# A change to a kernel

A Trainium2 kernel in raw Bass. Each change is traced through the code before it is run; then its result is given, and at the end why.

## The inputs

From the reference program:

~~~python
D_MODEL = 1024
BATCH = 1
SEQ = 256
DEPTH = 2
CHUNK = 64
N_MIXERS = 2
POOL_WINDOWS = (2, 4, 8, 16)
N_POOL_GROUPS = len(POOL_WINDOWS)
POOL_GROUP_DIM = D_MODEL // N_POOL_GROUPS
HEAD_DIM = 64
N_HEADS = D_MODEL // HEAD_DIM
Q_BLOCK = 128
D_FF_DENSE = ((8 * D_MODEL // 3 + 127) // 128) * 128
N_EXPERTS = 8
TOP_K = 2
D_FF_EXPERT = 7 * D_MODEL // 2
RMS_EPS = 1e-6
N_POOL_LAYERS = (DEPTH + 1) // 2
N_ATTN_LAYERS = DEPTH // 2
N_DENSE_LAYERS = (DEPTH + 1) // 2
N_MOE_LAYERS = DEPTH // 2
NEG_INF = -1e30
kernel_name = "hybrid_pool_fox_moe_trunk"
_drawn_inputs = setup_inputs
def setup_inputs(seed: int = 0) -> dict:
    key = jax.random.key(seed)
    ks = jax.random.split(key, 16)
    D, H = D_MODEL, N_HEADS
    def nrm(k, shape, fan_in):
        return jax.random.normal(k, shape, jnp.float32) * (fan_in ** -0.5)
    x = jax.random.normal(ks[0], (BATCH, SEQ, D), jnp.float32)
    norm_g = 1.0 + 0.05 * jax.random.normal(ks[1], (DEPTH, 4, D), jnp.float32)
    pool_w = nrm(ks[2], (N_POOL_LAYERS, N_POOL_GROUPS, POOL_GROUP_DIM, POOL_GROUP_DIM), POOL_GROUP_DIM)
    pool_scale = 1.0 + 0.1 * jax.random.normal(ks[3], (N_POOL_LAYERS, D), jnp.float32)
    attn_w_in = nrm(ks[4], (N_ATTN_LAYERS, D, 3 * D + H), D)
    attn_b_f = 3.0 + 0.5 * jax.random.normal(ks[5], (N_ATTN_LAYERS, H), jnp.float32)
    attn_w_out = nrm(ks[6], (N_ATTN_LAYERS, D, D), D)
    ffn_w_gate = nrm(ks[7], (N_DENSE_LAYERS, D, D_FF_DENSE), D)
    ffn_w_up = nrm(ks[8], (N_DENSE_LAYERS, D, D_FF_DENSE), D)
    ffn_w_down = nrm(ks[9], (N_DENSE_LAYERS, D_FF_DENSE, D), D_FF_DENSE)
    moe_w_router = nrm(ks[10], (N_MOE_LAYERS, D, N_EXPERTS), D)
    moe_w_gate = nrm(ks[11], (N_MOE_LAYERS, N_EXPERTS, D, D_FF_EXPERT), D)
    moe_w_up = nrm(ks[12], (N_MOE_LAYERS, N_EXPERTS, D, D_FF_EXPERT), D)
    moe_w_down = nrm(ks[13], (N_MOE_LAYERS, N_EXPERTS, D_FF_EXPERT, D), D_FF_EXPERT)
    return {"x": x, "norm_g": norm_g, "pool_w": pool_w, "pool_scale": pool_scale,
            "attn_w_in": attn_w_in, "attn_b_f": attn_b_f, "attn_w_out": attn_w_out,
            "ffn_w_gate": ffn_w_gate, "ffn_w_up": ffn_w_up, "ffn_w_down": ffn_w_down,
            "moe_w_router": moe_w_router, "moe_w_gate": moe_w_gate,
            "moe_w_up": moe_w_up, "moe_w_down": moe_w_down}
def setup_inputs(seed=0):
    import zlib
    import numpy as np
    out = dict(_drawn_inputs(seed))
    spreads = {}
    factors = {}
    for name, (base, spread) in spreads.items():
        noise = np.random.default_rng([zlib.crc32(name.encode()), seed]).standard_normal(out[name].shape)
        drawn = base * np.exp(spread * noise) if base else spread * noise
        out[name] = __import__('jax').numpy.asarray(drawn.astype(out[name].dtype))
    for name, factor in factors.items():
        out[name] = (out[name] * factor).astype(out[name].dtype)
    return out
~~~

## The kernel

This version passes the check below. Parts that the changes do not touch are left out, as marked.

~~~python
from contextlib import ExitStack
import numpy as np
import concourse.bass as bass
from concourse import mybir
P = 128
D = 1024
KB = D // P
T = 256
TB = T // P
HALF = 512
POOL_WINDOWS = (2, 4, 8, 16)
POOL_G = len(POOL_WINDOWS)
H = 16
HD = D // H
LO_ROW = 64
F_DENSE = 2816
FG = 256
N_FG = F_DENSE // FG
E = 8
# ... lines 20 to 24 left out
RAW_SLOTS = 10
# ... lines 26 to 29 left out
QK_U0 = V_U0 + 4
OUT_U0 = QK_U0 + H // 2
MOE_U0 = OUT_U0 + 4
# ... lines 33 to 43 left out
C_IDENT = 0
C_ONES = 128
C_TRIS = 256
C_MASK = 384
# ... lines 48 to 54 stand in the diff
    n = 1
    for tb in range(TB):
        for i, to in enumerate((sel, sel2)):
            ops.tensor_scalar(to[:, tb, :], iota, gpos[:, tb, i:i + 1], None, ALU.is_equal).then_inc(chain, 1)
            n += 1
    eng.wait_ge(chain, before + n)
    for tb in range(TB):
        ops.tensor_tensor(gsel[:, tb, :], sel[:, tb, :], gate[:, tb, 0:1].to_broadcast([P, P]),
                          ALU.mult).then_inc(chain, 1)
        n += 1
    eng.wait_ge(chain, before + n)
    ops.tensor_tensor(sel[:, :, :], sel[:, :, :], sel2[:, :, :], ALU.add).then_inc(ready, 1)
    eng.wait_ge(ready, ready_count)
    for tb in range(TB):
# ... lines 69 to 76 left out
def trunk(nc, x_d, norm_g, pool_w, pool_scale, w_in, b_f, w_out, ffn_gate, ffn_up, ffn_down,
# ... lines 78 to 85 left out
    with ExitStack() as ctx:
        def sb(name, shape, dt=f32):
            return ctx.enter_context(nc.sbuf_tensor(name, shape, dt))
        def sem(name):
            return ctx.enter_context(nc.semaphore(name))
# ... lines 91 to 95 left out
        xn = sb("xn", [P, TB, D])
        h_hi = sb("h_hi", [P, KB, T], f32r)
        h_lo = sb("h_lo", [P, KB, T], f32r)
# ... lines 99 to 106 left out
        consts = sb("consts", [P, C_ALL])
        sums = sb("sums", [P, 8, TB, 2])
        root_t = sb("root_t", [P, 5, TB])
        rstd = sb("rstd", [P, 8, TB])
        silu = sb("silu", [P, HALF])
# ... lines 112 to 116 left out
        ctab = sb("ctab", [P, 12, E])
        ahead = sb("ahead", [P, E, E])
        prod = sb("prod", [P, TB, 2, E])
# ... lines 120 to 125 stand in the diff
        with ExitStack() as attn:
            def sa(name, shape, dt=f32):
                return attn.enter_context(nc.sbuf_tensor(name, shape, dt))
            qk = sa("qk", [P, 2 * T])
            logit = sa("logit", [P, 2, 3 * P])
            pT = sa("pT", [P, 2, 3 * P])
            fz = sa("fz", [H, T])
# ... lines 133 to 137 left out
            nmx = sa("nmx", [P, H // 2, 4])
            den = sa("den", [P, H // 2, 4])
            rden = sa("rden", [P, H // 2, 4])
# ... lines 141 to 146 stand in the diff
        gselT = sb("gselT", [P, T])
        sel2 = sb("sel2", [P, TB, P])
        lg = sb("lg", [P, TB, E])
# ... lines 150 to 172 left out
        bank = [ctx.enter_context(nc.psum_tensor(f"bank{i}", [P, HALF], f32)) for i in range(8)]
        ident = consts[:, C_IDENT:C_IDENT + P]
# ... lines 175 to 178 left out
        unit_used = sem("unit_used")
# ... lines 180 to 188 left out
        gain_in = [sem("gain_in0"), sem("gain_in1")]
        out_in = sem("out_in")
# ... lines 191 to 196 stand in the diff
        y0_psum = sem("y0_psum")
        y_done = sem("y_done")
        scale_in = sem("scale_in")
        yg_done = sem("yg_done")
        x_done = sem("x_done")
        silu_done = sem("silu_done")
        act_done = sem("act_done")
        aT_psum = sem("aT_psum")
# ... lines 205 to 213 left out
        v_done = sem("v_done")
        q_done = sem("q_done")
        k_done = sem("k_done")
        s_psum = sem("s_psum")
# ... lines 218 to 255 left out
        def moe_landed(p, j):
            s, places = moe_slot(j), [moe_slot(i) for i in range(ROUND_UNITS)]
            here = 16 * places.count(s)
            before = on_slot[s] if s < RAW_SLOTS else 0
# ... lines 260 to 268 left out
        def u_gate(g):
            return FFN_U0 + (0 if g == 0 else 3 * g - 1 + 0)
        def u_up(g):
            return u_gate(g) + 1
# ... lines 273 to 292 left out
        def sq_at(n, tb):
            if n == 0:
                return tb + 1
# ... lines 296 to 302 stand in the diff
            return u % RAW_SLOTS if u < MOE_U0 else moe_slot(u - MOE_U0)
        def blocks_of(slot, n):
            return slot.rearrange("p (b n) -> p b n", n=n)
        def part(t, s, n):
            return blocks_of(t[:, s, :], n)
        def input_part(t, phase, b):
            if phase == 0:
                return t[:, 2 * b:2 * b + 2, :]
            return t[:, 4 * (b % 2):4 * (b % 2) + 4, (b // 2) * P:(b // 2 + 1) * P]
        def input_bank(phase, b):
            return (3, 7, 1, 2)[b] if phase == 3 and b < 4 else b
        def bank_blocks(phase, b):
            return bank[input_bank(phase, b)][:, :].rearrange("p (b n) -> p b n", n=T if phase == 0 else P)
        block = ctx.enter_context(nc.Block())
        @block.sync
        def _(sp):
            def rows(w, first, blocks, col, n):
                return w[first * P:(first + blocks) * P, col:col + n].rearrange("(b p) n -> p b n", p=P)
            def load(u, src, n):
                if u >= RAW_SLOTS:
                    sp.wait_ge(unit_used, u - RAW_SLOTS + 1)
                sp.dma_start(part(raw, u % RAW_SLOTS, n), src).then_inc(raw_in[u % RAW_SLOTS], 16)
            for tb in range(TB):
                sp.dma_start(x[:, tb, :], x_d[0, tb * P:(tb + 1) * P, :]).then_inc(x_in[tb], 16)
            sp.dma_start(gain[:, 0, :], norm_g[0, 0:1, :].to_broadcast([P, D])).then_inc(gain_first[0], 16)
            sp.dma_start(bands[:, :, :], bands_d).then_inc(bands_in, 16)
# ... lines 329 to 336 stand in the diff
            sp.dma_start(small_w[:, :, H:H + E],
                         w_router[0].rearrange("(k p) n -> p k n", p=P)).then_inc(small_in, 16)
            sp.dma_start(bf[:, :], b_f.rearrange("o h -> h o")).then_inc(small_in, 16)
# ... lines 340 to 388 left out
            def expert_b(p, e):
                gate_e, up_e, down_e = matrix(moe_gate, e), matrix(moe_up, e), matrix(moe_down, e)
                for s in range(-1, N_BG):
                    if s < N_BG - 1:
                        n, blocks = b_cols(s + 1), KB // units_b(s + 1)
# ... lines 394 to 409 left out
            for tb in range(TB):
                for half in range(2):
                    cols = slice(half * HALF, (half + 1) * HALF)
# ... lines 413 to 416 left out
        def _(sc):
# ... lines 418 to 422 left out
            def hi(u):
                split_hi(u % SPLIT_SLOTS, slot_of(u), landed[u],
                         u - SPLIT_SLOTS + 1 if u >= SPLIT_SLOTS else None)
# ... lines 426 to 430 left out
            def post_squares(n, tb, source, ready, squared, after=None):
                sc.wait_ge(*ready)
                for half in range(2):
                    if half == 1 and after is not None:
                        sc.wait_ge(yg_done, after)
                    nc.scalar.activation(squared(tb, half), source(tb, half), ACT.Square,
                                         accum_out=sums[:, n, tb, half:half + 1]).then_inc(sq_done, 1)
            def in_xn(tb, half):
                return xn[:, tb, half * HALF:(half + 1) * HALF]
            def in_v(tb, half):
# ... lines 441 to 443 left out
            def in_y(tb, half):
                return y[:, tb, half * HALF:(half + 1) * HALF]
# ... lines 446 to 466 stand in the diff
            def silu_group(q, used):
                sc.wait_ge(unit_used, used)
# ... lines 469 to 485 stand in the diff
                    hi(u_down(g) + 1)
                else:
                    hi(V_U0)
                    sc.wait_ge(unit_used, u_down(g - 1) + 1)
                    aT_high(g + 1, g + 1)
                    hi(V_U0 + 1)
            def ffn_out(tb, half):
# ... lines 493 to 502 stand in the diff
            sc.wait_ge(fz_done, 1)
# ... lines 504 to 514 stand in the diff
                for i in range(2):
                    sc.wait_ge(pT_psum, 2 * j + i + 1)
                    if j > 0:
                        sc.wait_ge(o_psum, j)
                    nc.scalar.activation(pT[:, i, :], bank[4 + i][:, 0:3 * P], ACT.Copy).then_inc(pT_done, 1)
            def out_hi(j):
                sc.wait_ge(o_psum, j + 1)
# ... lines 522 to 531 stand in the diff
                for i in range(2):
                    for b in range(TB):
                        sc.wait_ge(mx_done, 2 * j + i + 1)
                        nc.scalar.activation(logit[:, i, b * P:(2 * b + 1) * P], logit[:, i, b * P:(2 * b + 1) * P],
                                             ACT.Exp, bias=nmx[:, j, 2 * i + b:2 * i + b + 1],
                                             accum_out=den[:, j, 2 * i + b:2 * i + b + 1]).then_inc(exp_done, 1)
            hi(OUT_U0 + 2)
# ... lines 539 to 553 stand in the diff
            nc.scalar.activation(gtmp[:, :, 1:2], gtmp[:, :, 0:1], ACT.Exp).then_inc(gexp_done, 1)
            nc.scalar.activation(silu[:, 0:1], consts[:, C_ONES:C_ONES + 1], ACT.Silu)
            def he_hi(p, ahead=0):
                for i in range(2):
                    sc.wait_ge(he_psum, p * 3 + (3 * ahead + i + 1))
                    nc.scalar.activation(h_hi[:, 4 * i:4 * i + 4, 0:P], bank_blocks(3, 6 + i),
                                         ACT.Copy).then_inc(he_hi_done, 1)
            he_hi(0)
            hi(MOE_U0 + 3)
            sc.wait_ge(pairs_done, 1)
            pairs = sc.value_load(rtab_i[0:1, 0:1], min_val=PAIRS, max_val=PAIRS + X_PAIRS)
            with sc.Fori(0, pairs) as p:
# ... lines 566 to 569 left out
                def used(j):
# ... lines 571 to 617 left out
        def _(ve):
            steps = [0]
            def link(ins):
                steps[0] += 1
                ins.then_inc(dve, 1)
                ve.wait_ge(dve, steps[0])
# ... lines 624 to 627 left out
            def lo(u):
                split_lo(u % SPLIT_SLOTS, slot_of(u), u + 1)
            def root(n, first, blocks=1):
                m, m4, r, t, p = (root_t[:, i, first:first + blocks] for i in range(5))
                total = sums[:, n, first:first + blocks, 0]
                ve.wait_ge(sq_done, sq_at(n, first + blocks - 1))
                if n % 2:
                    link(nc.vector.tensor_tensor(total, total, sums[:, n, first:first + blocks, 1], ALU.add))
                nc.vector.tensor_scalar(m4, total, 0.25 / D, 0.25 * EPS, ALU.mult, ALU.add)
                link(nc.vector.tensor_scalar(m, total, 1.0 / D, EPS, ALU.mult, ALU.add))
                link(nc.vector.tensor_scalar(r.bitcast(i32), m.bitcast(i32), -0.5, float(0x5F3759DF),
                                             ALU.mult, ALU.add))
                for scaled, op in ((m, "newton"), (m4, None)):
                    if blocks == 1:
                        link(nc.vector.scalar_tensor_tensor(t, r, scaled, r, ALU.mult, ALU.mult))
                    else:
                        link(nc.vector.tensor_tensor(t, r, r, ALU.mult))
                        link(nc.vector.tensor_tensor(t, t, scaled, ALU.mult))
                    if op:
# ... lines 647 to 657 stand in the diff
                gain_landed(n)
                nc.vector.scalar_tensor_tensor(xn[:, tb, :], x[:, tb, :], rstd[:, n, tb:tb + 1],
                                               gain[:, n % 2, :], ALU.mult, ALU.mult).then_inc(xn_done, 1)
            def add_normed(n, tb, scaled):
                nc.vector.scalar_tensor_tensor(x[:, tb, :], scaled[:, tb, :], rstd[:, n, tb:tb + 1], x[:, tb, :],
                                               ALU.mult, ALU.add).then_inc(x_done, 1)
            def scale_bank(n, tb, to, source, ready, beside):
# ... lines 665 to 669 left out
                for half in (1, 0):
                    cols = slice(half * HALF, (half + 1) * HALF)
                    if beside and half == 0:
                        ve.wait_ge(sq_done, sq_at(n, tb) - 1)
                    nc.vector.tensor_tensor(to[:, tb, cols], source(tb, half), gain[:, n % 2, cols],
                                            ALU.mult).then_inc(yg_done, 1)
                yg[0] += 2
            def scaled_ready():
                ve.wait_ge(yg_done, yg[0])
            yg = [0]
# ... lines 680 to 688 stand in the diff
            root(0, 1)
# ... lines 690 to 695 stand in the diff
                    cols = slice(half * HALF, (half + 1) * HALF)
                    nc.vector.tensor_tensor(y[:, tb, cols], bank[4 + 2 * tb + half][:, :], scale[:, cols],
                                            ALU.mult).then_inc(y_done, 1)
            def pooled_gain(tb):
                ve.wait_ge(y_done, 2 * tb + 2)
                nc.vector.tensor_tensor(xn[:, tb, :], y[:, tb, :], gain[:, 1, :], ALU.mult).then_inc(yg_done, 1)
# ... lines 702 to 705 left out
            pooled_gain(0)
            root(1, 0)
# ... lines 708 to 725 stand in the diff
                                        ALU.subtract).then_inc(small_lo, 1)
            def gated(q, used):
                ve.wait_ge(silu_done, q)
# ... lines 729 to 747 stand in the diff
                    lo(V_U0 + 1)
            def ffn_out(tb, half):
                return bank[4 + 2 * tb + half][:, :]
            scale_bank(3, 0, y, ffn_out, (y0_psum, 2), True)
            root(3, 0)
# ... lines 753 to 772 stand in the diff
            ve.wait_ge(fl_done, 1)
            link(nc.vector.tensor_tensor(fz[:, :], fz[:, :], fl[:, :], ALU.add))
            nc.vector.tensor_tensor_scan(ncT[:, :], fz[:, :], fz[:, :], 0.0, ALU.add, ALU.bypass).then_inc(dve, 1)
# ... lines 776 to 780 left out
            nc.vector.tensor_tensor(ncT2[LO_ROW:LO_ROW + H, :], ncT[:, :], ncT2[0:H, :].bitcast(f32),
                                    ALU.subtract).then_inc(ncT_done, 1)
            lo(QK_U0 + 1)
            def out_lo(j):
                ve.wait_ge(o_hi_done, j + 1)
# ... lines 786 to 795 stand in the diff
                    if j > 0:
                        ve.wait_ge(pT_psum, 2 * (j - 1) + i + 1)
# ... lines 798 to 803 left out
                    nc.vector.tensor_scalar(nmx[:, j, 2 * i:2 * i + 2], mx[:, j, 2 * i:2 * i + 2], -1.0, None,
                                            ALU.mult).then_inc(mx_done, 1)
                if j > 0:
                    out_lo(j - 1)
                for i in range(2):
                    ve.wait_ge(exp_done, 4 * j + 2 * i + 2)
                    link(nc.vector.reciprocal(rden[:, j, 2 * i:2 * i + 2], den[:, j, 2 * i:2 * i + 2]))
                    for b in range(TB):
                        lt = logit[:, i, b * P:(2 * b + 1) * P]
                        step = nc.vector.tensor_scalar(lt, lt, rden[:, j, 2 * i + b:2 * i + b + 1], None, ALU.mult)
                    step.then_inc(p_done, 1)
# ... lines 815 to 820 stand in the diff
            iota8 = consts[:, C_IOTA:C_IOTA + E]
            tie, key, place, small, base, cap, big, incl, more, shift, first = (ctab[:, i, :] for i in range(11))
            nc.vector.tensor_scalar(tie, iota8, -1.0, float(E), ALU.mult, ALU.add)
# ... lines 824 to 828 left out
            for i, slots in enumerate((CAP_B, CAP)):
                nc.vector.memset(slots_step[:, i, :, :], float(slots))
            scale_bank(5, 0, v, attn_out, (y0_psum, 3), True)
# ... lines 832 to 852 stand in the diff
            for tb in range(TB):
                step = nc.vector.max_index(topi[:, tb, :], top[:, tb, :], lg[:, tb, :])
            link(step)
            link(nc.vector.tensor_copy(topf[:, :, :], topi[:, :, 0:2]))
            nc.vector.tensor_tensor(gtmp[:, :, 0:1], top[:, :, 1:2], top[:, :, 0:1], ALU.subtract).then_inc(gap_done, 1)
# ... lines 858 to 861 left out
            nc.vector.tensor_tensor(mboth[:, :, :], m12[:, :, 0, :], m12[:, :, 1, :], ALU.add).then_inc(m_done, 1)
            ve.wait_ge(m_done, 1)
            link(nc.vector.tensor_scalar(away[:, :, :], mboth[:, :, 0:1], float(-2 * T), float(2 * T),
                                         ALU.mult, ALU.add))
            ve.wait_ge(gexp_done, 1)
# ... lines 867 to 872 stand in the diff
            link(nc.vector.tensor_tensor(pos0[:, :, :], rank_ps[:, :, 0:1], away[:, :, :], ALU.add))
# ... lines 874 to 877 left out
            def he_lo(p, ahead=0, halves=range(2)):
                for i in halves:
                    ve.wait_ge(he_hi_done, p * 2 + (2 * ahead + i + 1))
                    nc.vector.tensor_tensor(h_lo[:, 4 * i:4 * i + 4, 0:P], bank_blocks(3, 6 + i),
                                            h_hi[:, 4 * i:4 * i + 4, 0:P].bitcast(f32),
                                            ALU.subtract).then_inc(he_lo_done, 1)
# ... lines 884 to 928 left out
            with ve.Fori(0, pairs) as p:
                def lo_e(j):
                    split_lo((MOE_U0 + j) % SPLIT_SLOTS, moe_slot(j), p * ROUND_UNITS + (MOE_U0 + j + 1))
                def used(j):
                    return p * ROUND_UNITS + (MOE_U0 + j + 1)
                def accumulate(scattered):
                    for tb in range(TB):
                        for half in range(2):
                            cols = slice(half * HALF, (half + 1) * HALF)
# ... lines 938 to 990 left out
            for tb in range(TB):
                for half in range(2):
                    cols = slice(half * HALF, (half + 1) * HALF)
                    nc.vector.scalar_tensor_tensor(x[:, tb, cols], xn[:, tb, cols], rstd[:, 7, tb:tb + 1],
                                                   x[:, tb, cols], ALU.mult, ALU.add).then_inc(x_done, 1)
        @block.tensor
        def _(pe):
            mm = nc.tensor.matmul
# ... lines 999 to 1002 left out
            def keep_warm(n, source=ident, to=bank[0]):
                for _ in range(n):
                    mm(to[:, 0:P], source, source, start=True, stop=True)
            def weights(u, n):
                s = u % SPLIT_SLOTS
# ... lines 1008 to 1018 stand in the diff
                for k in range(KB):
                    step = three(to, wide[:, k, 0:n], wide[:, k, n:2 * n], h_hi[:, k, :], h_lo[:, k, :],
                                 k == 0, k == KB - 1)
# ... lines 1022 to 1025 left out
            pe.wait_ge(xn_done, 1)
# ... lines 1027 to 1039 left out
            hi, lo = weights(0, FG)
            for tb in range(TB):
                tok = slice(tb * P, (tb + 1) * P)
                for g in range(POOL_G):
                    if tb == 0:
                        pe.wait_ge(h_lo_done, g + 1)
                    to = bank[4 + 2 * tb + g // 2][:, (g % 2) * FG:(g % 2 + 1) * FG]
                    for i in range(2):
                        k = 2 * g + i
                        step = three(to, h_hi[:, k, tok], h_lo[:, k, tok], hi[:, k, :], lo[:, k, :], i == 0, i == 1)
# ... lines 1050 to 1060 stand in the diff
                    step.then_inc(unit_used, 1)
            def transpose_act(q, sources):
                pe.wait_ge(act_done, q)
                pe.wait_ge(aT_lo_done, q - 1) if not isinstance(q, int) or q > 1 else None
                for i, source in enumerate(sources):
                    step = nc.tensor.transpose(bank[2][:, i * P:(i + 1) * P], source, ident)
# ... lines 1067 to 1074 stand in the diff
                if g < N_FG - 1:
                    pe.wait_ge(silu_done, g + 1)
                    ffn_in(u_gate(g + 1), bank[0])
# ... lines 1078 to 1081 left out
                hi, lo = weights(u_down(g), D)
                for tb in range(TB):
                    for half in range(2):
                        cols = slice(half * HALF, (half + 1) * HALF)
# ... lines 1086 to 1091 left out
                step.then_inc(unit_used, 1)
            def v_unit(i, blocks=range(TB)):
                hi, lo = weights(V_U0 + i, HALF)
                for tb in blocks:
                    tok = slice(tb * P, (tb + 1) * P)
                    for k in range(4):
                        kb = 4 * (i % 2) + k
                        step = three(bank[4 + 2 * (i // 2) + tb][:, :], h_hi[:, kb, tok], h_lo[:, kb, tok],
                                     hi[:, k, :], lo[:, k, :], kb == 0, kb == KB - 1)
                if TB - 1 in blocks:
                    step.then_inc(unit_used, 1)
# ... lines 1103 to 1113 stand in the diff
                for i in range(2):
                    pe.wait_ge(p_done, 2 * j + i + 1)
# ... lines 1116 to 1121 left out
            def head_outputs(j):
                if j > 0:
                    pe.wait_ge(o_lo_done, j)
                for i in range(2):
                    pe.wait_ge(pT_done, 2 * j + i + 1)
                    c = (2 * j + i) * HD
                    to = bank[6][i * HD:(i + 1) * HD, :]
# ... lines 1129 to 1131 left out
            for j in range(H // 2):
                hi, lo = weights(QK_U0 + j, T)
                if j == 0:
                    pe.wait_ge(v_done, 4)
                    pe.wait_ge(heads_in, 16)
                    pe.wait_ge(ncT_done, 1)
                for i in range(2):
                    for k in range(KB):
# ... lines 1140 to 1145 stand in the diff
                pe.wait_ge(q_done, j + 1)
                pe.wait_ge(k_done, j + 1)
# ... lines 1148 to 1163 left out
            def out_part(w, tb):
                hi, lo = weights(OUT_U0 + w, D)
                tok = slice(tb * P, (tb + 1) * P)
                for half in range(2):
                    cols = slice(half * HALF, (half + 1) * HALF)
# ... lines 1169 to 1174 left out
                if tb == 1:
                    step.then_inc(unit_used, 1)
# ... lines 1177 to 1179 left out
            pe.wait_ge(mx_done, H)
# ... lines 1181 to 1183 left out
            out_part(2, 0)
            out_part(1, 1)
# ... lines 1186 to 1196 stand in the diff
            for tb in range(TB):
                step = nc.tensor.transpose(bank[5][:, tb * E:(tb + 1) * E], lgT[:, tb * P:(tb + 1) * P], ident[0:E, 0:E])
# ... lines 1199 to 1201 left out
            ones, before = consts[:, C_ONES:C_ONES + P], consts[:, C_TRIS:C_TRIS + P]
# ... lines 1203 to 1206 left out
            mm(bank[5][:, 2 * E:3 * E], ones, mboth[:, 1, :], start=False, stop=True).then_inc(rank_psum, 1)
            def gather(ready, slots):
                pe.wait_ge(sel_ready, ready)
                for k in range(KB):
                    at = (k % (HALF // slots)) * slots
                    for tb in range(TB):
                        step = mm(bank[6 + k * slots // HALF][:, at:at + slots], xn[:, tb, k * P:(k + 1) * P],
                                  sel[:, tb, 0:slots], start=(tb == 0), stop=(tb == 1))
# ... lines 1215 to 1220 stand in the diff
                pe.wait_ge(lo_ready, p * ROUND_UNITS + (MOE_U0 + j + 1))
                return part(w_hi, s, n), blocks_of(lo_slot(moe_slot(j)), n)
            def expert_in(p, j, to, tokens=None):
                for i in range(2):
                    if tokens is not None:
                        pe.wait_ge(he_lo_done, tokens + i)
                    hi, lo = weights_e(p, j + i, HALF)
# ... lines 1228 to 1231 left out
                    step.then_inc(unit_used, 1)
            pe.wait_ge(silu_done, N_FG)
# ... lines 1234 to 1236 left out
            with pe.Fori(0, pairs) as p:
# ... lines 1238 to 1272 left out
                for g in range(N_EG):
# ... lines 1274 to 1287 left out
                    for i in range(2):
                        hi, lo = weights_e(p, j_down(g) + i, D)
                        for half in range(2):
                            cols = slice(half * HALF, (half + 1) * HALF)
# ... lines 1292 to 1328 left out
                with pe.If(p < pairs - 1):
                    pe.wait_ge(silu_done, q0 + ELEMENTWISE)
# ... lines 1331 to 1333 left out
                for tb in range(TB):
                    if tb == 1:
                        pe.wait_ge(he_lo_done, p * 2 + 4)
                    for half in range(2):
                        rows_t = slice(half * CAP_B, (half + 1) * CAP_B)
                        mm(bank[4 + 2 * tb + half][:, :], gselT[rows_t, tb * P:(tb + 1) * P], ye[rows_t, 0:HALF],
# ... lines 1340 to 1351 stand in the diff
            for tb in range(TB):
                nc.gpsimd.memset(y[:, tb, :], 0.0).then_inc(acc_done, 1)
# ... lines 1354 to 1360 left out
            for tb in range(TB):
                for i, to in enumerate((gsel, sel2)):
                    nc.gpsimd.tensor_tensor(to[:, tb, :], to[:, tb, :], gate[:, tb, i:i + 1].to_broadcast([P, P]),
                                            ALU.mult).then_inc(pool_step, 1)
# ... lines 1365 to 1417 left out
~~~

## The check

Each version is built for the chip and then run in the instruction-level simulator with its race detector on. The run must end, and the outputs must be finite and agree with the reference within bounds. A version can fail by a data race, a semaphore race, a deadlock, NaN or inf, wrong values, a read of memory that it has not written, or a refusal by the build. The simulator fills memory that was never written with NaN and refuses most reads of bytes that still belong to an earlier tile. The race detector takes semaphore waits and drains, with what follows from them, as order. Queue order serves between TensorE's matmuls and transposes, except in the row-tile case below; on another engine it does not order a compute instruction's write after an earlier compute instruction's read, whatever the distance. It also counts as data races, when nothing orders them, two engines on one PSUM bank and 32-partition quadrant, reads included; two matmuls from different row tiles of one tiling mode into one bank and quadrant; and two Pool instructions in which different Q7 cores both read or both write the same 16 partitions, the cores being counted from each operand's start partition. A wait on an engine's compute instruction covers its earlier compute instructions. Most reads of SBUF or PSUM bytes last written under another tensor's name are refused, padding included.

## Change 1, to the kernel above

~~~diff
--- before.py
+++ after.py
@@ -48,7 +48,7 @@
 C_IOTA = 768
 C_ALL = 896
 WARM_START = 24
-WARM = (32, 30, 10, 8, 28, 8)
+WARM = (14, 8, 18, 8, 5, 8, 9, 2, 5, 2)
 def select(eng, ops, chain, before, gpos, gpos_next, step, gate, sel, sel2, gsel, iota, ready,
            ready_count, done, ALU):
     ops.tensor_tensor(gpos_next[:, :, :], gpos[:, :, :], step, ALU.subtract).then_inc(chain, 1)
@@ -120,6 +120,7 @@
         wf2 = sb("wf2", [P, KB, 2 * H], f32r)
         wr2 = sb("wr2", [P, KB, 2 * E], f32r)
         bf = sb("bf", [H, 1])
+        gain_t = sb("gain_t", [P, 3, KB])
         with nc.sbuf_tensor("bands", [P, POOL_G, 3 * P], f32) as bands, \
                 nc.sbuf_tensor("scale", [P, D], f32) as scale:
             pass
@@ -141,6 +142,7 @@
             head_row = sa("head_row", [LO_ROW + H, H, P], f32r)
             o_lo = sa("o_lo", [P, KB, T], f32r)
             v = sa("v", [P, TB, D])
+            rstd_row = sa("rstd_row", [P, T])
         ye = sb("ye", [P, D])
         sel = sb("sel", [P, TB, P])
         gsel = sb("gsel", [P, TB, P])
@@ -191,6 +193,11 @@
         sq_done = sem("sq_done")
         dve = sem("dve")
         xn_done = sem("xn_done")
+        gain_t_in = sem("gain_t_in")
+        rstd_done = sem("rstd_done")
+        diag_done = sem("diag_done")
+        row_psum = sem("row_psum")
+        q_psum = sem("q_psum")
         tr_done = sem("tr_done")
         h_hi_done = sem("h_hi_done")
         h_lo_done = sem("h_lo_done")
@@ -296,7 +303,7 @@
             if n == 7:
                 return 20 + 2 * tb + 2
             before, pre = 2 + 6 * ((n - 1) // 2), n % 2 == 0
-            if n in (3, 4):
+            if n < 5:
                 return before + (4 + tb + 1 if pre else 2 * tb + 2)
             return before + 3 * tb + (3 if pre else 2)
         def slot_of(u):
@@ -329,8 +336,12 @@
             load(0, pool_w[0].rearrange("g (b p) n -> p (g b) n", p=P), FG)
             sp.dma_start(scale[:, :], pool_scale.to_broadcast([P, D])).then_inc(scale_in, 16)
             sp.dma_start(gain[:, 1, :], norm_g[0, 1:2, :].to_broadcast([P, D])).then_inc(gain_first[1], 16)
+            load(1, rows(ffn_gate[0], 0, KB, 0, FG), FG)
             sp.dma_start(consts[:, :], consts_d).then_inc(consts_in, 16)
-            load(1, rows(ffn_gate[0], 0, KB, 0, FG), FG)
+            for i, n in enumerate((2, 4, 6)):
+                sp.dma_start(gain_t[:, i, :],
+                             norm_g[n // 4, n % 4, :].rearrange("(k p) -> p k", p=P),
+                             allow_slow_non_contiguous=True).then_inc(gain_t_in, 16)
             load(2, rows(ffn_up[0], 0, KB, 0, FG), FG)
             sp.dma_start(small_w[:, :, 0:H],
                          w_in[0, :, 3 * D:3 * D + H].rearrange("(k p) n -> p k n", p=P)).then_inc(small_in, 16)
@@ -446,21 +457,29 @@
             def input_hi(phase, blocks=range(TB)):
                 for b in [2 * tb + i for tb in blocks for i in range(2)]:
                     sc.wait_ge(tr_done, 4 * phase + b + 1)
-                    nc.scalar.activation(input_part(h_hi, phase, b), bank_blocks(phase, b),
-                                         ACT.Copy).then_inc(h_hi_done, 1)
+                    if phase == 0:
+                        nc.scalar.activation(input_part(h_hi, phase, b), bank_blocks(phase, b),
+                                             ACT.Copy).then_inc(h_hi_done, 1)
+                        continue
+                    for k in range(4):
+                        g = 4 * (b % 2) + k
+                        step = nc.scalar.activation(input_part(h_hi, phase, b)[:, k, :], bank_blocks(phase, b)[:, k, :],
+                                                    ACT.Copy, scale=gain_t[:, phase - 1, g:g + 1])
+                    step.then_inc(h_hi_done, 1)
             for tb in range(TB):
                 sc.wait_ge(x_in[tb], 16)
                 squares(0, tb)
             hi(0)
             input_hi(0)
+            hi(1)
             post_squares(1, 0, in_y, (y_done, 2), in_v)
-            hi(1)
+            hi(2)
+            sc.wait_ge(gain_t_in, 48)
+            input_hi(1, [0])
+            post_squares(1, 1, in_y, (y_done, 4), in_v)
             squares(2, 0)
-            post_squares(1, 1, in_y, (y_done, 4), in_v)
-            hi(2)
-            input_hi(1, [0])
+            input_hi(1, [1])
             squares(2, 1)
-            input_hi(1, [1])
             sc.wait_ge(small_in, 48)
             nc.scalar.activation(wf2[:, :, 0:H], small_w[:, :, 0:H], ACT.Copy).then_inc(small_hi, 1)
             nc.scalar.activation(wr2[:, :, 0:E], small_w[:, :, H:H + E], ACT.Copy).then_inc(small_hi, 1)
@@ -469,17 +488,26 @@
                 if q is not None:
                     sc.wait_ge(act_done, q)
                 nc.scalar.activation(silu[:, :], bank[0][:, :], ACT.Silu).then_inc(silu_done, 1)
+            def silu_dense(q, used):
+                sc.wait_ge(unit_used, used)
+                if q is not None:
+                    sc.wait_ge(act_done, q)
+                for tb in range(TB):
+                    cols = slice(tb * FG, (tb + 1) * FG)
+                    step = nc.scalar.activation(silu[:, cols], bank[0][:, cols], ACT.Silu, scale=rstd[:, 2, tb:tb + 1])
+                step.then_inc(silu_done, 1)
             def aT_high(hi_count, q):
                 sc.wait_ge(aT_psum, q)
                 nc.scalar.activation(aT_hi[:, :], bank[2][:, :],
                                      ACT.Copy).then_inc(aT_hi_done, 1)
             hi(3)
-            silu_group(None, u_gate(0) + 1)
+            sc.wait_ge(rstd_done, 2)
+            silu_dense(None, u_gate(0) + 1)
             for g in range(N_FG):
                 if g < N_FG - 1:
                     hi(u_up(g + 1))
                     hi(u_down(g))
-                    silu_group(g + 1, u_gate(g + 1) + 1)
+                    silu_dense(g + 1, u_gate(g + 1) + 1)
                     if g > 0:
                         sc.wait_ge(unit_used, u_down(g - 1) + 1)
                     aT_high(g + 1, g + 1)
@@ -493,10 +521,10 @@
                 return bank[4 + 2 * tb + half][:, :]
             post_squares(3, 0, ffn_out, (y0_psum, 2), in_xn, after=3)
             post_squares(3, 1, ffn_out, (unit_used, V_U0), in_xn)
+            input_hi(2, [0])
             squares(4, 0)
-            input_hi(2, [0])
+            input_hi(2, [1])
             squares(4, 1)
-            input_hi(2, [1])
             hi(V_U0 + 2)
             hi(V_U0 + 3)
             hi(QK_U0)
@@ -504,11 +532,12 @@
             nc.scalar.activation(fe[:, :], fe[:, :], ACT.Exp, scale=-1.0).then_inc(fe_done, 1)
             sc.wait_ge(fe_done, 1)
             nc.scalar.activation(fl[:, :], fe[:, :], ACT.Ln, bias=1.0).then_inc(fl_done, 1)
+            sc.wait_ge(rstd_done, 4)
             for half in range(2):
                 sc.wait_ge(unit_used, V_U0 + 2 * half + 2)
                 for tb in range(TB):
                     nc.scalar.activation(v[:, tb, half * HALF:(half + 1) * HALF], bank[4 + 2 * half + tb][:, :],
-                                         ACT.Copy).then_inc(v_done, 1)
+                                         ACT.Copy, scale=rstd[:, 4, tb:tb + 1]).then_inc(v_done, 1)
                 if half == 0:
                     hi(QK_U0 + 1)
             def pT_copy(j):
@@ -522,10 +551,6 @@
                 nc.scalar.activation(o_hi[:, j, :], bank[6][:, 0:T], ACT.Copy).then_inc(o_hi_done, 1)
             for j in range(H // 2):
                 hi(QK_U0 + j + 2)
-                sc.wait_ge(unit_used, QK_U0 + j + 1)
-                if j > 0:
-                    sc.wait_ge(s_psum, 2 * j)
-                nc.scalar.activation(qk[:, 0:T], bank[0][:, 0:T], ACT.Copy, scale=HD ** -0.5).then_inc(q_done, 1)
                 if j > 0:
                     pT_copy(j - 1)
                     out_hi(j - 1)
@@ -539,15 +564,15 @@
             pT_copy(H // 2 - 1)
             out_hi(H // 2 - 1)
             hi(OUT_U0 + 3)
+            hi(MOE_U0)
             def attn_out(tb, half):
                 return bank[(3, 7, 1, 2)[2 * tb + half]][:, :]
             post_squares(5, 0, attn_out, (y0_psum, 3), in_xn, after=7)
+            input_hi(3, [0])
             squares(6, 0)
             post_squares(5, 1, attn_out, (unit_used, MOE_U0), in_xn, after=9)
-            input_hi(3, [0])
+            input_hi(3, [1])
             squares(6, 1)
-            hi(MOE_U0)
-            input_hi(3, [1])
             for j in range(1, 3):
                 hi(MOE_U0 + j)
             sc.wait_ge(gap_done, 1)
@@ -647,11 +672,17 @@
                         link(nc.vector.scalar_tensor_tensor(r, t, -3.0, r, ALU.add, ALU.mult))
                 link(nc.vector.tensor_scalar(p, t, -3.0 / 16, 5.0 / 8, ALU.mult, ALU.add))
                 link(nc.vector.tensor_tensor(p, p, t, ALU.mult))
-                link(nc.vector.scalar_tensor_tensor(rstd[:, n, first:first + blocks], p, -15.0 / 16, r,
-                                                    ALU.add, ALU.mult))
+                last = nc.vector.scalar_tensor_tensor(rstd[:, n, first:first + blocks], p, -15.0 / 16, r,
+                                                      ALU.add, ALU.mult)
+                if n in (2, 4, 6):
+                    last.then_inc(rstd_done, 1)
+                else:
+                    link(last)
             def gain_landed(n):
                 if n < 2:
                     ve.wait_ge(gain_first[n], 16)
+                elif n == 6:
+                    ve.wait_ge(gain_in[0], 16)
                 else:
                     ve.wait_ge(gain_in[n % 2], 16 * (n // 2))
             def norm_x(n, tb):
@@ -680,9 +711,18 @@
             def input_lo(phase, blocks=range(TB)):
                 for b in [2 * tb + i for tb in blocks for i in range(2)]:
                     ve.wait_ge(h_hi_done, 4 * phase + b + 1)
-                    nc.vector.tensor_tensor(input_part(h_lo, phase, b), bank_blocks(phase, b),
-                                            input_part(h_hi, phase, b).bitcast(f32),
-                                            ALU.subtract).then_inc(h_lo_done, 1)
+                    if phase == 0:
+                        nc.vector.tensor_tensor(input_part(h_lo, phase, b), bank_blocks(phase, b),
+                                                input_part(h_hi, phase, b).bitcast(f32),
+                                                ALU.subtract).then_inc(h_lo_done, 1)
+                        continue
+                    for k in range(4):
+                        g = 4 * (b % 2) + k
+                        step = nc.vector.scalar_tensor_tensor(
+                            input_part(h_lo, phase, b)[:, k, :], bank_blocks(phase, b)[:, k, :],
+                            gain_t[:, phase - 1, g:g + 1], input_part(h_hi, phase, b)[:, k, :].bitcast(f32),
+                            ALU.mult, ALU.subtract)
+                    step.then_inc(h_lo_done, 1)
             nc.vector.memset(silu[:, :], 1.0).then_inc(ones_done, 1)
             root(0, 0)
             norm_x(0, 0)
@@ -690,6 +730,7 @@
             norm_x(0, 1)
             lo(0)
             input_lo(0)
+            lo(1)
             def pooled(tb):
                 ve.wait_ge(*((y0_psum, 1), (unit_used, 1))[tb])
                 for half in range(2):
@@ -708,18 +749,16 @@
             scaled_ready()
             add_normed(1, 0, xn)
             pooled(1)
-            root(2, 0)
-            norm_x(2, 0)
-            lo(1)
+            ve.wait_ge(gain_t_in, 48)
             input_lo(1, [0])
             pooled_gain(1)
             root(1, 1)
             scaled_ready()
             add_normed(1, 1, xn)
             lo(2)
+            input_lo(1, [1])
+            root(2, 0)
             root(2, 1)
-            norm_x(2, 1)
-            input_lo(1, [1])
             for i, (wide, at, n) in enumerate(((wf2, 0, H), (wr2, H, E))):
                 ve.wait_ge(small_hi, i + 1)
                 nc.vector.tensor_tensor(wide[:, :, n:2 * n], small_w[:, :, at:at + n], wide[:, :, 0:n].bitcast(f32),
@@ -729,19 +768,30 @@
                 ve.wait_ge(unit_used, used)
                 ve.wait_ge(aT_psum, q - 1) if not isinstance(q, int) or q > 1 else None
                 nc.vector.tensor_tensor(act[:, :], silu[:, :], bank[1][:, :], ALU.mult).then_inc(act_done, 1)
+            def gated_dense(q, used):
+                ve.wait_ge(silu_done, q)
+                ve.wait_ge(unit_used, used)
+                if q > 1:
+                    ve.wait_ge(aT_psum, q - 1)
+                for tb in range(TB):
+                    cols = slice(tb * FG, (tb + 1) * FG)
+                    step = nc.vector.scalar_tensor_tensor(act[:, cols], bank[1][:, cols], rstd[:, 2, tb:tb + 1],
+                                                          silu[:, cols], ALU.mult, ALU.mult)
+                step.then_inc(act_done, 1)
             def aT_low(q):
                 ve.wait_ge(aT_hi_done, q)
                 nc.vector.tensor_tensor(aT_lo[:, :], bank[2][:, :], aT_hi[:, :].bitcast(f32),
                                         ALU.subtract).then_inc(aT_lo_done, 1)
             lo(3)
-            gated(1, u_up(0) + 1)
+            ve.wait_ge(rstd_done, 2)
+            gated_dense(1, u_up(0) + 1)
             for g in range(N_FG):
                 if g < N_FG - 1:
                     lo(u_up(g + 1))
                     lo(u_down(g))
                     aT_low(g + 1)
                     lo(u_down(g) + 1)
-                    gated(g + 2, u_up(g + 1) + 1)
+                    gated_dense(g + 2, u_up(g + 1) + 1)
                 else:
                     lo(V_U0)
                     aT_low(g + 1)
@@ -753,20 +803,25 @@
             scaled_ready()
             add_normed(3, 0, y)
             scale_bank(3, 1, y, ffn_out, None, False)
-            root(4, 0)
-            norm_x(4, 0)
+            input_lo(2, [0])
             root(3, 1)
-            input_lo(2, [0])
             scaled_ready()
             add_normed(3, 1, y)
-            root(4, 1)
-            norm_x(4, 1)
             input_lo(2, [1])
             lo(V_U0 + 2)
+            root(4, 0)
+            root(4, 1)
+            ve.wait_ge(rstd_done, 4)
+            for tb in range(TB):
+                nc.vector.tensor_scalar(act[:, tb * P:(tb + 1) * P], ident, rstd[:, 4, tb:tb + 1], None,
+                                        ALU.mult).then_inc(diag_done, 1)
             lo(V_U0 + 3)
+            ve.wait_ge(row_psum, 1)
+            link(nc.vector.tensor_copy(rstd_row[:, :], bank[3][:, 0:T]))
             ve.wait_ge(small_in, 48)
             ve.wait_ge(f_psum, 1)
-            link(nc.vector.tensor_scalar(fz[:, :], bank[2][0:H, 0:T], bf[:, 0:1], None, ALU.add))
+            link(nc.vector.tensor_tensor(fz[:, :], bank[2][0:H, 0:T], rstd_row[0:H, :], ALU.mult))
+            link(nc.vector.tensor_scalar(fz[:, :], fz[:, :], bf[:, 0:1], None, ALU.add))
             nc.vector.scalar_tensor_tensor(fe[:, :], fz[:, :], -1.0, fz[:, :], ALU.mult, ALU.max).then_inc(fz_done, 1)
             link(nc.vector.tensor_scalar(fz[:, :], fz[:, :], -1.0, 0.0, ALU.mult, ALU.max))
             lo(QK_U0)
@@ -786,10 +841,13 @@
                 nc.vector.tensor_tensor(o_lo[:, j, :], bank[6][:, 0:T], o_hi[:, j, :].bitcast(f32),
                                         ALU.subtract).then_inc(o_lo_done, 1)
             for j in range(H // 2):
-                ve.wait_ge(unit_used, QK_U0 + j + 1)
+                ve.wait_ge(q_psum, j + 1)
                 if j > 0:
                     ve.wait_ge(s_psum, 2 * j)
-                nc.vector.tensor_copy(qk[:, T:2 * T], bank[3][:, 0:T]).then_inc(k_done, 1)
+                nc.vector.scalar_tensor_tensor(qk[:, 0:T], bank[0][:, 0:T], HD ** -0.5, rstd_row[:, :], ALU.mult,
+                                               ALU.mult).then_inc(q_done, 1)
+                ve.wait_ge(unit_used, QK_U0 + j + 1)
+                nc.vector.tensor_tensor(qk[:, T:2 * T], bank[3][:, 0:T], rstd_row[:, :], ALU.mult).then_inc(k_done, 1)
                 lo(QK_U0 + j + 2)
                 for i in range(2):
                     ve.wait_ge(s_psum, 2 * j + i + 1)
@@ -815,6 +873,7 @@
             lo(OUT_U0 + 2)
             out_lo(H // 2 - 1)
             lo(OUT_U0 + 3)
+            lo(MOE_U0)
             def attn_out(tb, half):
                 return bank[(3, 7, 1, 2)[2 * tb + half]][:, :]
             iota = consts[:, C_IOTA:C_IOTA + P]
@@ -832,21 +891,24 @@
             root(5, 0)
             scaled_ready()
             add_normed(5, 0, v)
-            root(6, 0)
-            norm_x(6, 0)
+            input_lo(3, [0])
             scale_bank(5, 1, v, attn_out, (unit_used, MOE_U0), True)
             root(5, 1)
             scaled_ready()
             add_normed(5, 1, v)
-            input_lo(3, [0])
+            root(6, 0)
+            input_lo(3, [1])
+            ve.wait_ge(rstd_done, 5)
+            norm_x(6, 0)
             root(6, 1)
-            norm_x(6, 1)
-            input_lo(3, [1])
-            lo(MOE_U0)
             ve.wait_ge(lgT_psum, 1)
             nc.vector.tensor_copy(lgT, bank[4][0:E, 0:T]).then_inc(lgT_done, 1)
             ve.wait_ge(lg_psum, 1)
-            link(nc.vector.tensor_copy(lg[:, :, :], bank[5][:, 0:TB * E].rearrange("p (b e) -> p b e", e=E)))
+            ve.wait_ge(rstd_done, 6)
+            for tb in range(TB):
+                step = nc.vector.tensor_scalar(lg[:, tb, :], bank[5][:, tb * E:(tb + 1) * E], rstd[:, 6, tb:tb + 1], None,
+                                               ALU.mult)
+            link(step)
             for tb in range(TB):
                 step = nc.vector.max(top[:, tb, :], lg[:, tb, :])
             link(step)
@@ -867,6 +929,7 @@
             link(nc.vector.tensor_scalar(gtmp[:, :, 2:3], gtmp[:, :, 1:2], 1.0, None, ALU.add))
             link(nc.vector.reciprocal(gate[:, :, 0:1], gtmp[:, :, 2:3]))
             link(nc.vector.tensor_tensor(gate[:, :, 1:2], gate[:, :, 0:1], gtmp[:, :, 1:2], ALU.mult))
+            norm_x(6, 1)
             ve.wait_ge(rank_psum, 1)
             rank_ps = bank[5][:, 0:TB * E].rearrange("p (b e) -> p b e", e=E)
             count = bank[5][:, TB * E:(TB + 1) * E]
@@ -1008,11 +1071,11 @@
                 pe.wait_ge(lo_ready, u + 1)
                 return part(w_hi, s, n), blocks_of(lo_slot(slot_of(u)), n)
             def input_transposed(phase, tb):
-                pe.wait_ge(xn_done, 2 * phase + tb + 1)
+                pe.wait_ge(x_done, 2 * (phase - 1) + tb + 1)
                 for i in range(2):
                     for k in range(4):
                         c = (4 * i + k) * P
-                        step = nc.tensor.transpose(bank[input_bank(phase, 2 * tb + i)][:, k * P:(k + 1) * P], xn[:, tb, c:c + P],
+                        step = nc.tensor.transpose(bank[input_bank(phase, 2 * tb + i)][:, k * P:(k + 1) * P], x[:, tb, c:c + P],
                                                    ident)
                     step.then_inc(tr_done, 1)
             def three_t(to, wide, n):
@@ -1050,11 +1113,13 @@
                 step.then_inc((y0_psum, unit_used)[tb], 1)
             pe.wait_ge(consts_in, 16)
             keep_warm(WARM[0])
-            def ffn_in(u, to, blocks=range(TB)):
+            def ffn_in(u, to, blocks=range(TB), fresh=False):
                 hi, lo = weights(u, FG)
                 for tb in blocks:
                     tok = slice(tb * P, (tb + 1) * P)
                     for k in range(KB):
+                        if fresh and k % 4 == 0:
+                            pe.wait_ge(h_lo_done, 4 + 2 * tb + k // 4 + 1)
                         step = three(to[:, tb * FG:(tb + 1) * FG], h_hi[:, k, tok], h_lo[:, k, tok],
                                      hi[:, k, :], lo[:, k, :], k == 0, k == KB - 1)
                 if TB - 1 in blocks:
@@ -1067,8 +1132,8 @@
                 step.then_inc(aT_psum, 1)
             for tb in range(TB):
                 input_transposed(1, tb)
-                pe.wait_ge(h_lo_done, 4 + 2 * tb + 2)
-                ffn_in(u_gate(0), bank[0], [tb])
+                keep_warm(WARM[6 + tb], to=bank[4])
+                ffn_in(u_gate(0), bank[0], [tb], True)
                 ffn_in(u_up(0), bank[1], [tb])
             pe.wait_ge(x_done, 2)
             for g in range(N_FG):
@@ -1103,11 +1168,18 @@
             keep_warm(WARM[1])
             for tb in range(TB):
                 input_transposed(2, tb)
+                keep_warm(WARM[8 + tb], to=bank[3 - 3 * tb])
+                pe.wait_ge(h_lo_done, 2 * 4 + 2 * tb + 1)
+                v_unit(0, [tb])
                 pe.wait_ge(h_lo_done, 2 * 4 + 2 * tb + 2)
-                v_unit(0, [tb])
                 v_unit(1, [tb])
             pe.wait_ge(small_lo, 2)
             three_t(bank[2][0:H, 0:T], wf2, H).then_inc(f_psum, 1)
+            for tb in range(TB):
+                pe.wait_ge(diag_done, tb + 1)
+                step = mm(bank[3][:, tb * P:(tb + 1) * P], consts[:, C_ONES:C_ONES + P], act[:, tb * P:(tb + 1) * P],
+                          start=True, stop=True)
+            step.then_inc(row_psum, 1)
             v_unit(2)
             v_unit(3)
             def heads_transposed(j):
@@ -1140,6 +1212,8 @@
                         cols = slice(i * P, (i + 1) * P)
                         step = three(bank[3 * i][:, 0:T], hi[:, k, cols], lo[:, k, cols],
                                      h_hi[:, k, :], h_lo[:, k, :], k == 0, k == KB - 1)
+                    if i == 0:
+                        step.then_inc(q_psum, 1)
                 step.then_inc(unit_used, 1)
                 if j > 0:
                     heads_transposed(j - 1)
@@ -1186,11 +1260,11 @@
             pe.wait_ge(o_lo_done, H // 2)
             out_part(3, 0)
             out_part(2, 1)
+            input_transposed(3, 0)
             out_part(3, 1)
-            keep_warm(WARM[2])
-            input_transposed(3, 0)
+            keep_warm(WARM[2], to=bank[5])
+            input_transposed(3, 1)
             keep_warm(WARM[4], to=bank[5])
-            input_transposed(3, 1)
             pe.wait_ge(h_lo_done, 4 * 4)
             three_t(bank[4][0:E, 0:T], wr2, E).then_inc(lgT_psum, 1)
             pe.wait_ge(lgT_done, 1)
@@ -1215,6 +1289,7 @@
                     if at + slots == HALF:
                         step.then_inc(he_psum, 1)
             keep_warm(WARM[3])
+            pe.wait_ge(xn_done, 4)
             gather(2, CAP)
             def weights_e(p, j, n):
                 s = (MOE_U0 + j) % SPLIT_SLOTS
@@ -1340,12 +1415,12 @@
                            start=True, stop=True).then_inc(sc_psum, 1)
         @block.gpsimd
         def _(po):
-            free = {2: (xn_done, 2), 3: (x_done, 2), 4: (xn_done, 4), 5: (x_done, 4), 6: (xn_done, 6), 7: (x_done, 6)}
-            for n in range(2, 8):
+            free = {3: (x_done, 2), 6: (xn_done, 2), 5: (x_done, 4), 7: (x_done, 6)}
+            for n in (6, 3, 5, 7):
                 po.wait_ge(*free[n])
                 po.dma_start(gain[:, n % 2, :],
                              norm_g[n // 4, n % 4:n % 4 + 1, :].to_broadcast([P, D])).then_inc(gain_in[n % 2], 16)
-                if n == 2:
+                if n == 6:
                     po.wait_ge(y_done, 4)
                     po.dma_start(head_row[:, :, :], heads_d.bitcast(f32r)).then_inc(heads_in, 16)
             po.wait_ge(unit_used, MOE_U0)
~~~

### Trace

1. Hunks in order.
- WARM gets ten entries.
- `gain_t` [P,3,KB] is added, and `rstd_row` [P,T] goes on the `attn` stack.
- Semaphores `gain_t_in`, `rstd_done`, `diag_done`, `row_psum`, `q_psum` are new.
- `sq_at` uses the pair order for n<5.
- SP: `load(1)` moves up; three `gain_t` DMAs are added.
- ACT: `input_hi` scales by gain; `squares`, `input_hi` and `hi` are reordered; `silu_dense` is new; `v` is scaled; the q copy is removed; `hi(MOE_U0)` moves earlier.
- DVE: `root` signals `rstd_done`; `norm_x(2)` and `norm_x(4)` are removed; `input_lo` scales; `gated_dense`, the diagonals in `act`, `rstd_row` and q are added; `lg` is scaled.
- PE: transposes read `x`; waits become `x_done`; more `keep_warm` calls; the diagonal matmul is added; `input_transposed(3,0)` moves before `out_part(3,1)`; `xn_done` 4 is awaited before `gather`.
- Pool: gain loads in the order 6, 3, 5, 7.

2. Do the `sq_done` counts match? ACT issues squares(0,*) = 1,2; post(1,0) = 3,4; post(1,1) = 5,6; squares(2,*) = 7,8. `sq_at` gives n=1: 2+2=4, 2+4=6; n=2: 7, 8. Next, n=3: 10, 12 and n=4: 13, 14, with ACT issuing post(3,0), post(3,1), squares(4,*). For n=5,6 ACT runs post(5,0) 15,16; squares(6,0) 17; post(5,1) 18,19; squares(6,1) 20. The formula gives 16, 19 and 17, 20. All agree.

3. Gain loads: n=6 waits `xn_done` 2, after both reads of `gain[:, 0]`. `gain_landed(6)` waits `gain_in[0]` 16, its only load. n=3 waits `x_done` 2, behind both `pooled_gain`. n=5 needs 32 and n=7 needs 48 on `gain_in[1]`: they are the second and third loads. `xn_done` now ends at 4: norm_x(0,*) gives 1,2 and norm_x(6,*) gives 3,4, which PE awaits before gathering.

4. `gain_t`: three DMAs share one semaphore, but both readers wait for all 48, and the Trainium skill's DMA page says only the full count means that data landed. Element [p,k] is `norm_g[k*128+p]`; block g = 4*(b%2)+k matches column c=(4i+k)*P. Rows 0, 1, 2 are n=2, 4, 6 = [0,2], [1,0], [1,2]. ACT takes a [128,1] scale; DVE has one PSUM input, one SBUF input and a pointer scalar, all from partition 0. Legal.

5. Phase 1 trips. PE waits `x_done` 1 and transposes x into banks 0,1. `keep_warm(..., to=bank[4])`: is pooled(0) still reading bank 4? `add_normed(1,0)` follows `y_done` 2, so its reads have ended. `ffn_in` fresh at k=0 waits `h_lo_done` 5, when bank 0 has been read by both engines; k=4 waits 6, bank 1. For tb=1 the waits are 7 and 8, from banks 2,3.
Cycle? PE's up(0) for tb=0 needs `lo(2)`; DVE reaches it after `add_normed(1,1)`, needing sq 6, from ACT post(1,1) after `input_hi(1,[0])`, which needs only tr 6. DVE's `input_lo(1,[1])` is after `lo(2)`. No cycle.

6. `root` for n in (2, 4, 6) no longer links its last instruction. Before the next use, root(3,0), DVE has waited `rstd_done` 2. For 4 it waits 4; for 6 it waits 5 and then 6. ACT waits 2 before `silu_dense` and 4 before `v`. Each reader of `rstd` is covered.

7. Dense gating: tokens lie on partitions, so `rstd[:,2,tb]` is right for columns tb*FG. Silu(rstd*g) times rstd*u is the reference value. The increment sits on the second half, and a wait covers the first. `silu` is reused after `act_done` q, `act` after `aT_psum` q-1.

8. Phase 2. PE waits `x_done` 3 and writes banks 0,1; silu and gated reads finished earlier in DVE's and PE's chain. Warm matmuls go to bank 3 (tb=0), free since phase 1; then transposes go to 2,3. After tb=1 they go to bank 0, with `h_lo_done` 10 already awaited. `v_unit(0,[tb])` uses kb 0..3, covered by 9 and 11; `v_unit(1)` by 10 and 12. `v_unit(0)` writes bank 4 or 5, read before `x_done` 3.

9. Diagonal: is `act` still being transposed by PE? aT_low(11) waited `aT_hi_done` 11, behind `aT_psum` 11. ones.T @ diag gives rstd[token] on every partition, into bank 3 after `h_lo_done` 12. DVE copies after `row_psum`. QK j=0 overwrites bank 3 for k only after `ncT_done`, later in DVE than the linked copy. Cycle? PE waits `diag_done` before `v_unit(2)`; DVE before it needs `hi(V_U0+2)` and sq 14, neither needing units 2 or 3 of V. `lo(V_U0+3)` needs `hi(V_U0+3)`; the slot guard is earlier V units, provided SPLIT_SLOTS is at least 3, as `hi(0..2)` before phase 1 suggests. Open by itself.

10. Attention. DVE waits `q_psum` j+1 and, for j>0, `s_psum` 2j before writing q. It reads bank 0 while PE fills bank 3: different banks. k waits `unit_used`. PE waits `q_done` and `k_done`, so bank 0 is not rewritten for j+1 early. j=0, 3 and 7 give counts 1, 4, 8. The ACT waits removed with the q copy were `unit_used` QK_U0+j+1 and `s_psum` 2j; the remaining ACT work waits on `pT_psum`, `o_psum`, `mx_done`. `fz` = f*rstd_row + bf, each step linked.

11. Phase 3. `input_transposed(3,0)` writes banks 3,7 on `x_done` 5, after root(5,0) saw sq 16 and both scalings. Needed before: y0_psum 3, from `out_part(3,0)`, issued earlier. ACT's post(5,1) waits `unit_used` MOE_U0, from `out_part(3,1)`, which follows the transposes without needing ACT beyond post(5,0). Does the early `hi(MOE_U0)` block post(5,0)? With three slots it needs OUT units 0,1 used, and `out_part(1,1)` precedes. The raw slot's reload is governed by `moe_slot` and SP lines left out. `yg_done` 7 and 9 still match.

12. Overwrites of `xn`: `squares`' scratch is left out. If it is xn[:,tb], squares(2) to post(3) is ordered by `rstd_done` 2, squares(4) to post(5) by `rstd_done` 4, and norm_x(6,tb) by sq 17/20. `x` is read by PE and next written by add_normed two stages later, behind `h_lo_done` and further chains. `h_hi` is rewritten after `tr_done`, hence after PE's earlier reads.

13. Router: logits from x*gain, then times rstd[:,6,tb] per token partition in `lg`, linked before `max`. Rank matmuls into bank 5 follow `m_done`. norm_x(6,1) runs before DVE's `rank_psum` wait, so PE's new wait is met.

14. Space: growth is 96 bytes plus 1 KiB on the attn stack; the total cannot be formed. Which MoE buffers overlay `rstd_row` lies in omitted lines; its last read precedes `k_done` 8.

15. Weighing: counts, banks and scaling close everywhere printed. The riskiest new access is the row matmul into bank 3 and its reuse, closed by `ve.wait_ge(row_psum, 1)` and `pe.wait_ge(ncT_done, 1)`. Residual risk is the early `hi(MOE_U0)` and the omitted overlay. The forecast is a pass.

Verdict before the run: it passes the check (chance of passing: 82 in 100).

### Result

The version passed the check. It also gave the right result on a Trainium2 chip.

## Why change 1 passed

A near version failed with a data race:

~~~text
PsumBankConflict: PSUM bank conflict (core 0): Activation READ(bank3) and the earlier PE WRITE(bank3) both use PSUM bank 3, partitions 0-31, and nothing orders them: the earlier instruction is PE instruction #177 and engine Activation is only synchronized with PE instructions through #175.
Prior Instruction I-3274 :  PE Matmult out=[dt.float32@bank3_set:[[512, 128], [1, 128]]] in=[dt.float32@consts_set:[[896, 128], [1, 128]], dt.float32@consts_set:[[896, 128], [1, 128]]] start_tensor_calc=True stop_tensor_calc=True tile_size=(128, 128) tile_position=(0, 0) 
[cut]
~~~

From that version to this one:

~~~diff
--- before.py
+++ after.py
@@ -304,5 +304,7 @@
                 return 20 + 2 * tb + 2
             before, pre = 2 + 6 * ((n - 1) // 2), n % 2 == 0
-            return before + (4 + tb + 1 if pre else 2 * tb + 2)
+            if n < 5:
+                return before + (4 + tb + 1 if pre else 2 * tb + 2)
+            return before + 3 * tb + (3 if pre else 2)
         def slot_of(u):
             return u % RAW_SLOTS if u < MOE_U0 else moe_slot(u - MOE_U0)
@@ -1131,5 +1133,5 @@
             for tb in range(TB):
                 input_transposed(1, tb)
-                keep_warm(WARM[6 + tb], to=bank[3])
+                keep_warm(WARM[6 + tb], to=bank[4])
                 ffn_in(u_gate(0), bank[0], [tb], True)
                 ffn_in(u_up(0), bank[1], [tb])
~~~

The easiest place to break was the filler after the phase 1 transposes. For tb=1, `input_transposed(1, tb)` fills banks 2 and 3 and increments `tr_done`. ACT's `input_hi(1, [1])` then reads bank 3 with only that count as order.

In the near version `keep_warm(WARM[6 + tb], to=bank[3])` follows at once, with `WARM[7]` = 2. These matmuls come after the last increment ACT waits for, so nothing orders them with its read. They would also overwrite transposed columns. The message shows a `Matmult` with both operands from `consts`, `start_tensor_calc=True`, a write to bank 3 and an ACT read. ACT is synchronized through #175, and #177 is the writer. That fits the last transpose followed by two filler matmuls, so tb=1 is the likely trip.

The other hunk, in `sq_at`, is a separate repair that this message does not concern: the old formula gives 18 for n=5, tb=1, while ACT's order in the passing version ends `post_squares(5, 1, ...)` at 19.

The passing line sends them `to=bank[4]`. Bank 4's earlier reader is `pooled(0)`. PE has waited `x_done` 1, which `add_normed(1, 0, xn)` gives after `y_done` 2, and ACT reads no bank 4 there. The deciding rule is that two engines may not use one bank and quadrant unordered. It stands in the message and in the Trainium skill's PSUM page.

The trace in hindsight. The forecast was right. Step 5 decided it: it asks who still reads bank 4 and closes that with `x_done` 1 after `y_done` 2, which holds for tb=1 as well. It does not say why bank 3 would be wrong there, and step 15 ranks the `row_psum` matmul as riskier. Step 9 leans on a guess at `SPLIT_SLOTS`; steps 11, 12 and 14 leave slot reloads, the scratch of `squares` and the overlay open. The simulator pass settles those doubts for the check; the separate chip run gave the right result, without showing each ordering.

To carry over. When filler matmuls are placed after transposes that signal another engine, check that their target bank is none that the signalled engine is about to read, on every trip, and that the target's last reader is already waited for.
